# A change to a kernel

A Trainium2 kernel in raw Bass. Each change is traced through the code before it is run; then its result is given, and at the end why.

## The inputs

From the reference program:

~~~python
D_MODEL = 1024
BATCH = 1
SEQ = 512
DEPTH = 2
D_MLSTM = D_MODEL
N_MLSTM_HEADS = 4
MLSTM_HEAD_DIM = D_MLSTM // N_MLSTM_HEADS
D_CONV = D_MODEL
N_CONV_GROUPS = 8
D_MIX = D_MLSTM + D_CONV
D_IN_PROJ = 2 * D_MLSTM + 2 * D_CONV
MLSTM_CONV_K = 4
CONFORMER_CONV_K = 31
CHUNK = 128
D_FF = 4 * D_MODEL
N_ADA = 6
EPS = 1e-6
DEPTH_2 = 1
HEAD_DIM = 64
A_HEADS = 8
A_KV_HEADS = 2
IDX_HEADS = 8
IDX_DIM = 64
TOPK_MAX = 256
B_HEADS = 8
B_KV_HEADS = 2
WINDOW = 128
Q_BLOCK = 128
D_FF_2 = 4 * D_MODEL
ROPE_THETA = 10000.0
RMS_EPS = 1e-6
LN_EPS = 1e-6
A_Q = A_HEADS * HEAD_DIM
A_KV = A_KV_HEADS * HEAD_DIM
IDX_Q = IDX_HEADS * IDX_DIM
B_Q = B_HEADS * HEAD_DIM
B_KV = B_KV_HEADS * HEAD_DIM
SPLIT_SIZES = (A_Q, A_KV, A_KV, IDX_Q, IDX_DIM, IDX_HEADS, B_Q, B_KV, B_KV, D_MODEL, D_MODEL)
D_IN = sum(SPLIT_SIZES)
_drawn_inputs = setup_inputs
def setup_inputs(seed=0):
    out = dict(first_inputs(seed))
    for name, value in second_inputs(seed + 1).items():
        if name != "x":
            out[name + "_2"] = value
    return out
def setup_inputs(seed=0):
    import zlib
    import numpy as np
    out = dict(_drawn_inputs(seed))
    spreads = {}
    factors = {'b_conv_m': 4.332,
     'g_mh': 3.299,
     'b_dw': 3.629,
     'b_cn': 6.398,
     'attn_norm_w_2': 5.682,
     'idx_k_norm_w_2': 8.0,
     'idx_k_norm_b_2': 8.0,
     'sinks_2': 33.28,
     'mlp_norm_w_2': 3.331,
     'final_norm_w_2': 8.011}
    for name, (base, spread) in spreads.items():
        noise = np.random.default_rng([zlib.crc32(name.encode()), seed]).standard_normal(out[name].shape)
        drawn = base * np.exp(spread * noise) if base else spread * noise
        out[name] = __import__('jax').numpy.asarray(drawn.astype(out[name].dtype))
    for name, factor in factors.items():
        out[name] = (out[name] * factor).astype(out[name].dtype)
    return out
~~~

## The kernel

This version passes the check below. Parts that the changes do not touch are left out, as marked.

~~~python
from contextlib import ExitStack
import numpy as np
import concourse.bass as bass
from concourse import mybir
ALU = mybir.AluOpType
ACT = mybir.ActivationFunctionType
F32 = mybir.dt.float32
F32R = mybir.dt.float32r
P = 128
T = 512
D = 1024
NT = D // P
# ... lines 13 to 16 left out
EPS = 1e-6
# ... lines 18 to 60 left out
    def did(self, instruction):
        instruction.then_inc(self.sem, 1)
        self.n += 1
        return self.n
    def wait(self, n=None):
        v = self.n if n is None else n
        for register, per in self.loops:
            v = register * per + v
        self.eng.wait_ge(self.sem, v)
# ... lines 70 to 203 left out
def program(nc, w, out):
    ctx = ExitStack()
    with ctx:
# ... lines 207 to 270 left out
        x_rows = region_f[:, SA:SA + BLK * D].rearrange("p (s d) -> p s d", s=BLK)
# ... lines 272 to 282 left out
        vtok = region_f[:, SF:SF + BLK * D].rearrange("p (s c) -> p s c", s=BLK)
# ... lines 284 to 312 left out
        XT = region_f[:, SF:SF + BLK * D].rearrange("p (s d) -> p s d", s=BLK)
        out_rows = region_f[:, SA:SA + BLK * D].rearrange("p (s d) -> p s d", s=BLK)
        final_gain = region_f[:, SG:SG + D]
        squares_2 = region_f[:, SE:SE + D]
# ... lines 317 to 354 left out
        y_summed = Signal(sem("output_summed"), 2)
        cross_summed = Signal(sem("residual_products_summed"), 2)
        y_root = Signal(sem("output_root"), 2)
        y_rstd = Signal(sem("output_rstd"), 2)
        y_spread = Signal(sem("output_rstd_spread"), 2)
# ... lines 360 to 460 left out
        dve_sem = sem("vector_steps")
# ... lines 462 to 491 left out
        def wait(eng, place, signal, n):
            eng.wait_ge(signal.sem, place.value(signal, n))
        def settled(eng):
            eng.sem_inc(passed, 1)
# ... lines 496 to 510 left out
        def _(sp):
# ... lines 512 to 514 left out
            def load(plan, i, src, dst=None):
                wait_used(sp, place, plan, i - RING)
                settled(sp)
# ... lines 518 to 529 left out
            def load_ada(layer, columns, k, slot=SG, halves=(0, 1)):
                for b in halves:
                    wait(sp, place, (ada_used, ada_summed)[b], k + 1)
                    settled(sp)
# ... lines 534 to 537 left out
            def load_group(plan, i0, first, second, g, k_ada=None):
# ... lines 539 to 541 left out
                load_quad(plan, i0, lambda r, c: first(r, c), 0, (g * D, g * D + CW))
                group_ada(0)
                for p in range(2, 4):
                    load_pair(plan, i0 + 2 * p, lambda r, c: first(r, c), 0, g * D + p * CW)
                if plan is SECOND:
                    for h in range(2):
                        for c in range(NT // 2):
                            load(plan, i0 + 8 + 4 * h + c, rows_of(second(g * D + 2 * P * c, h * T)),
                                 lambda slot: whole(slot, 2 * T).rearrange("p (k c) -> p k c", k=2))
                    return
                for p in range(4):
                    load_pair(plan, i0 + 8 + 2 * p, lambda r, c: second(r, c), g * D, p * CW,
# ... lines 554 to 577 left out
            for l in range(LAYERS):
# ... lines 579 to 594 left out
                load_quad(LAYER, I_GLU, w_in, 0, (3 * D, 2 * D), first_units)
# ... lines 596 to 599 left out
                for p in range(1, 4):
                    load_pair(LAYER, I_GLU + 4 * p, w_in, 0, 3 * D + p * CW)
                    if p == 2:
                        whole_unit(7, 5)
                    load_pair(LAYER, I_GLU + 4 * p + 2, w_in, 0, 2 * D + p * CW)
# ... lines 605 to 616 left out
                for p in range(4):
                    load_pair(LAYER, I_Z + 2 * p, w_in, 0, D + p * CW)
                def w_out(r, c):
                    return w["w_out"][l, r:r + KC * P, c:c + CW]
                for p in range(4):
                    load_pair(LAYER, I_OUT + 2 * p, w_out, D, p * CW)
# ... lines 623 to 678 left out
        def _(pool):
# ... lines 680 to 688 left out
            pool.memset(eps_col, EPS).then_inc(pool_sem, 1)
# ... lines 690 to 807 left out
        def _(act):
# ... lines 809 to 835 left out
            def output_stats(place, b, slot, gain, ready, weights):
# ... lines 837 to 846 left out
                wait(act, place, y_summed, b + 1)
                deviation(place, y_totals, D, y_root)
                weights(NT - 1)
                wait(act, place, x_summed, b + 1)
                deviation(place, x_sums, D, x_root, BLK)
# ... lines 852 to 907 left out
            for s in range(BLK):
                ins = act.activation(region_f[:, SF + s * D:SF + (s + 1) * D], x_rows[:, s, :], ACT.Square,
# ... lines 910 to 912 left out
            deviation(Place(), x_sums, D, root_ready)
# ... lines 914 to 1265 left out
            def square_sums(k, s, part, signal):
                at = s % 2 * D // 2 if part.shape[1] < D else 0
# ... lines 1268 to 1290 left out
        def _(dve):
            steps = Steps(dve, dve_sem)
            pending = []
            def ada_take():
                while pending:
                    place, k, dst = pending.pop()
                    wait(dve, place, ada_cols, k + 1)
                    settled(dve)
# ... lines 1299 to 1325 left out
                pending.append((place, k, dst))
            def inverse_root(v, q, r, y, signal):
                steps.did(dve.reciprocal(y, r))
                steps.wait()
                steps.did(dve.tensor_tensor(q, v, y, ALU.mult))
                steps.wait()
                steps.did(dve.scalar_tensor_tensor(q, q, -0.5, y, ALU.mult, ALU.mult))
                steps.wait()
                dve.scalar_tensor_tensor(y, q, 1.5, y, ALU.add, ALU.mult).then_inc(signal.sem, 1)
            def refine(sums, n, count, signal, found=None):
                r, y = root[:, 0:count], inv_cols[:, 0:count]
                v, q = sums[:, 2 * P:2 * P + count], sums[:, 3 * P:3 * P + count]
                found = sums[:, 0:count] if found is None else found
                steps.did(dve.tensor_scalar(v, found, 1.0 / n, EPS, ALU.mult, ALU.add))
                inverse_root(v, q, r, y, signal)
            def normalise(place, gain, move, last_gains):
                wait(dve, place, r_ready, 1)
                def value(t):
                    if t >= 2:
                        wait(dve, place, hs_ready, t - 1)
                    dve.scalar_tensor_tensor(va[:, t % 2, :], X[:, t, :], gain(t), rb,
                                             ALU.mult, ALU.mult).then_inc(hv_ready.sem, 1)
                def low(t):
                    wait(dve, place, hh_ready, t + 1)
                    dve.scalar_tensor_tensor(tile_r(SB_, t), va[:, t % 2, :], move(t), tile_r(SA, t).bitcast(F32),
                                             ALU.add, ALU.subtract).then_inc(hs_ready.sem, 1)
                for half in (0, BLK):
                    if half:
                        last_gains()
                    value(half)
                    for t in range(half, half + BLK):
                        if t + 1 < half + BLK:
                            value(t + 1)
                        low(t)
            def residual_product(place, b, slot, gain, t):
                k = t if t >= CHAINED else min(t, 1)
                ins = dve.scalar_tensor_tensor(cross(b, k), PM[2][:], gain(t), tile(slot, t), ALU.mult, ALU.mult)
                if t >= CHAINED:
                    ins.then_inc(cross_ready.sem, 1)
                    return
                steps.did(ins)
                if t == 0:
                    return
                steps.wait()
                ins = dve.tensor_tensor(cross(b, 0), cross(b, 0), cross(b, 1), ALU.add)
                if t < CHAINED - 1:
                    steps.did(ins)
                else:
                    ins.then_inc(cross_ready.sem, 1)
            def residual_beside(place, b, t):
                if t > CHAINED:
                    wait(dve, place, cross_ready, 3 * b + t - CHAINED + 1)
                elif t:
                    steps.wait()
                steps.did(dve.tensor_copy(PM[2][:], X[:, t, :]))
            def gain_columns(b, dst):
                steps.wait()
                g = scale[:, dst * NT + CHAINED:(dst + 1) * NT]
                steps.did(dve.tensor_tensor(one_gain[:, b, :, 1], g, g, ALU.mult))
            def boundary(place, b, slot, n, gain, gain_next, move):
                sums, beside = PM[3], PB[2]
                v, q, u = (beside[:, k * BLK:(k + 1) * BLK] for k in range(3))
                by_kind = sums[:, 0:2 * BLK].rearrange("p (s k) -> p k s", k=2)
                r_out, r_x, w = inv_cols[:, 0:BLK], inv_cols[:, BLK:2 * BLK], root[:, 2 * BLK:3 * BLK]
                x0 = 8 * (b + 1)
                def scaled(t):
                    steps.did(dve.tensor_tensor(passing(t), tile(slot, t), rb_out, ALU.mult))
                def moved(t):
                    dve.scalar_tensor_tensor(X[:, t, :], passing(t), gain(t), X[:, t, :], ALU.mult,
                                             ALU.add).then_inc(x_ready.sem, 1)
                def value(t):
                    wait(dve, place, x_ready, x0 + t + 1)
                    dve.scalar_tensor_tensor(passing(t), X[:, t, :], gain_next(t), rb,
                                             ALU.mult, ALU.mult).then_inc(hv_ready.sem, 1)
                def low(t):
                    wait(dve, following, hh_ready, 8 * n + t + 1)
                    if move is not None:
                        ins = dve.scalar_tensor_tensor(tile_r(SB_, t), passing(t), move(t), tile_r(SA, t).bitcast(F32),
                                                       ALU.add, ALU.subtract)
                    else:
# ... lines 1406 to 1414 stand in the diff
                steps.wait()
                wait(dve, place, cross_summed, b + 1)
                steps.did(dve.scalar_tensor_tensor(u, PB[1][:, 0:BLK], 2.0, w, ALU.mult, ALU.add))
                steps.wait()
                steps.did(dve.tensor_tensor(u, u, r_out, ALU.mult))
                steps.wait()
                steps.did(dve.tensor_tensor(u, u, x_sums, ALU.add))
                steps.wait()
# ... lines 1423 to 1433 stand in the diff
                    value(t)
                    if t < NT - 1:
                        if t:
                            wait(dve, following, hs_ready, 8 * n + t)
                        scaled(t + 1)
                        steps.wait()
                        moved(t + 1)
                    low(t)
            def hidden(place, o0, k0):
                def low(t):
                    wait(dve, place, fh_ready, k0 + t + 1)
                    dve.tensor_tensor(tile_r(SD, t), va[:, t % 2, :], tile_r(SC, t).bitcast(F32),
                                      ALU.subtract).then_inc(fs_ready.sem, 1)
                for t in range(NT):
                    wait(dve, place, relu_ready, k0 + t + 1)
                    if t >= 2:
                        wait(dve, place, fs_ready, k0 + t - 1)
                    dve.scalar_tensor_tensor(va[:, t % 2, :], bank(o0 + t)[:], 0.0, sqt[:, t % 2, :],
                                             ALU.max, ALU.mult).then_inc(taken[(o0 + t) % 4].sem, 1)
                    if t:
                        low(t - 1)
                low(NT - 1)
            def mlp_group(place, plan, o0, k0, between=None, first=None, final=None):
                hidden(place, o0, k0)
                wait(dve, Place(place.layer), y_cleared, 1)
                settled(dve)
                for t in range(NT):
                    if between is not None and t % 2 == 0:
                        between(t // 2)
                    o = o0 + NT + t
                    if first is not None:
                        first(t)
                    wait_done(dve, place, plan, o)
                    dve.tensor_tensor(tile(SE, t), bank(o)[:], tile(SE, t), ALU.add).then_inc(taken[o % 4].sem, 1)
                    if final is not None:
                        wait_taken(dve, place, o)
                        final(t)
            def conv_pair(place, t0, taps, weight, src, dst, bias, signal, counted, begin=0, end=None, beside={}):
                end = taps if end is None else end
                steps.wait()
                for k in range(begin, end):
                    if k in beside:
                        beside[k]()
                    for t in (t0, t0 + 1):
                        wk = cols[:, weight + k * NT + t:weight + k * NT + t + 1]
                        running = PM[2 + t % 2][:]
                        sum_in = tile(dst, t) if k == begin else running
                        sum_out = tile(dst, t) if k == end - 1 else running
                        if k == 0:
                            ins = dve.tensor_scalar(sum_out, src(t, k, T), wk, bias(t), ALU.mult, ALU.add)
                        else:
                            if k > begin:
                                steps.wait(steps.n - 1 if k < taps - 1 or t == t0 else steps.n)
                            ins = dve.scalar_tensor_tensor(sum_out, src(t, k, T), wk, sum_in, ALU.mult, ALU.add)
                        if k < taps - 1:
                            steps.did(ins)
                        else:
                            ins.then_inc(signal.sem, 1)
                if end == taps:
                    wait(dve, place, signal, counted)
            def long_conv(place, t0, begin=0, end=CONV_C, beside={}):
                conv_pair(place, t0, CONV_C, V_WDW, gated, SC, lambda t: cols[:, V_BDW + t:V_BDW + t + 1], cv_ready,
                          conv_count(t0 + 1), begin, end, beside)
            def short_conv(place, t0):
                wait(dve, place, xmh_ready, t0 + 2)
                conv_pair(place, t0, CONV_M, V_WCM, xm, SF, lambda t: zero, c4_ready, t0 + 2)
            dve.wait_ge(consts.sem, 1)
            steps.did(dve.tensor_scalar(neg_ident, ident[0:HEADS, 0:HEADS], -1.0, None, ALU.mult))
            steps.did(dve.tensor_tensor(gate_pick, ident[:, 0:8], ident[:, 40:48], ALU.add))
            for at in (80, 120):
                steps.wait()
                steps.did(dve.tensor_tensor(gate_pick, gate_pick, ident[:, at:at + 8], ALU.add))
            steps.did(dve.tensor_tensor(row_pick[:], ident[:, 0:8], ident[:, 32:40], ALU.add))
            for at in (64, 96):
                steps.wait()
                steps.did(dve.tensor_tensor(row_pick[:], row_pick[:], ident[:, at:at + 8], ALU.add))
            dve.wait_ge(c_act.sem, 1)
            def take_params(place):
                wait(dve, place, cols_done, 1)
                steps.wait()
# ... lines 1514 to 1521 left out
            settled(dve)
            refine(PM[1], D, BLK, r_small, x_sums)
            take_params(Place())
            for l in range(LAYERS):
# ... lines 1526 to 1677 left out
                def floor_squares():
# ... lines 1679 to 1685 left out
                    steps.did(dve.tensor_scalar(met, met, MOST, EPS ** 0.5, ALU.min, ALU.mult))
# ... lines 1687 to 1704 left out
                settled(dve)
# ... lines 1706 to 1737 left out
                settled(dve)
# ... lines 1739 to 1984 left out
            steps.did(dve.tensor_scalar(PM[3][:, 2 * P:2 * P + BLK], square_cols(0), 1.0 / D, EPS, ALU.mult, ALU.add))
# ... lines 1986 to 2012 left out
            steps.did(dve.tensor_scalar(first_half, square_cols(1), 1.0 / D, EPS, ALU.mult, ALU.add))
# ... lines 2014 to 2017 left out
            dve.scalar_tensor_tensor(v, square_cols(2), 1.0 / D, first_half, ALU.mult, ALU.add).then_inc(final_ready.sem, 1)
# ... lines 2019 to 2022 left out
            for s in range(BLK):
                dve.scalar_tensor_tensor(out_rows[:, s, T:D], XT[:, s, T:D], final_inv[:, s:s + 1], final_gain[:, T:D],
                                         ALU.mult, ALU.mult).then_inc(out_ready[1].sem, 1)
        @block.tensor
        def _(pe):
# ... lines 2028 to 2104 left out
            def boundary(place, b):
                for t in range(CHAINED, NT):
# ... lines 2107 to 2109 left out
                    if last:
                        ins.then_inc(y_summed.sem, 1)
# ... lines 2112 to 2115 left out
                spread(PM[1], inv_cols[:, 0:BLK]).then_inc(y_spread.sem, 1)
# ... lines 2117 to 2120 left out
            def params_columns(place, l):
                wait(pe, place, params_loaded, 16 * PARAM_DMAS)
                settled(pe)
# ... lines 2124 to 2166 left out
            for l in range(LAYERS):
# ... lines 2168 to 2268 left out
                settled(pe)
# ... lines 2270 to 2616 left out
def kernel(**inputs):
# ... lines 2618 to 2626 left out
    out = nc.dram_tensor("out_x", (1, T, D), F32, kind="ExternalOutput").ap()
# ... lines 2628 to 2630 left out
~~~

## The check

Each version is built for the chip and then run in the instruction-level simulator with its race detector on. The run must end, and the outputs must be finite and agree with the reference within bounds. A version can fail by a data race, a semaphore race, a deadlock, NaN or inf, wrong values, a read of memory that it has not written, or a refusal by the build. The simulator fills memory that was never written with NaN and refuses most reads of bytes that still belong to an earlier tile. The race detector takes semaphore waits and drains, with what follows from them, as order. Queue order serves between TensorE's matmuls and transposes, except in the row-tile case below; on another engine it does not order a compute instruction's write after an earlier compute instruction's read, whatever the distance. It also counts as data races, when nothing orders them, two engines on one PSUM bank and 32-partition quadrant, reads included; two matmuls from different row tiles of one tiling mode into one bank and quadrant; and two Pool instructions in which different Q7 cores both read or both write the same 16 partitions, the cores being counted from each operand's start partition. A wait on an engine's compute instruction covers its earlier compute instructions. Most reads of SBUF or PSUM bytes last written under another tensor's name are refused, padding included.

## Change 1, to the kernel above

~~~diff
--- before.py
+++ after.py
@@ -1406,9 +1406,11 @@
                         ins = dve.tensor_tensor(tile_r(SB_, t), passing(t), tile_r(SA, t).bitcast(F32), ALU.subtract)
                     ins.then_inc(hs_ready.sem, 1)
                 following = Place(place.layer + b)
+                wait(dve, place, y_summed, b + 1)
+                settled(dve)
+                steps.did(dve.tensor_scalar(v, by_kind[:, 0, :], 1.0 / D, EPS, ALU.mult, ALU.add))
                 wait(dve, place, y_root, b + 1)
                 settled(dve)
-                steps.did(dve.tensor_scalar(v, by_kind[:, 0, :], 1.0 / D, EPS, ALU.mult, ALU.add))
                 inverse_root(v, q, root[:, 0:BLK], r_out, y_rstd)
                 wait(dve, place, y_rstd, b + 1)
                 steps.did(dve.tensor_tensor(w, by_kind[:, 1, :], r_out, ALU.mult))
@@ -1423,11 +1425,12 @@
                 dve.tensor_scalar(x_sums, u, 0.0, None, ALU.max).then_inc(x_summed.sem, 1)
                 wait(dve, place, x_summed, b + 1)
                 steps.did(dve.tensor_scalar(v, x_sums, 1.0 / D, EPS, ALU.mult, ALU.add))
-                wait(dve, place, y_spread, b + 1)
-                scaled(0)
                 wait(dve, place, x_root, b + 1)
                 settled(dve)
                 inverse_root(v, q, root[:, BLK:2 * BLK], r_x, x_rstd)
+                wait(dve, place, y_spread, b + 1)
+                scaled(0)
+                steps.wait()
                 moved(0)
                 wait(dve, place, x_spread, b + 1)
                 for t in range(NT):
~~~

### Trace

1. The diff, hunk by hunk.
- Hunk 1, in VectorE's `boundary`: the `tensor_scalar` that writes `v` (PB[2], PSUM) from `by_kind[:, 0, :]` (PM[3]) moves above `wait(dve, place, y_root, b + 1)`. A new `wait(dve, place, y_summed, b + 1)` and one more `settled(dve)` go in front of it.
- Hunk 2: `wait y_spread` and `scaled(0)` move below the second `inverse_root` (signal `x_rstd`). A `steps.wait()` is added before `moved(0)`.

2. Is the moved read of PM[3] ordered after its writer? TensorE's `boundary` raises it inside its loop with `ins.then_inc(y_summed.sem, 1)` under `if last:`. ScalarE waits on the same count, `wait(act, place, y_summed, b + 1)`. The signal is `Signal(..., 2)`, so the values run 1, 2 for b = 0, 1 in the first layer and continue in later layers. VectorE uses the same expression with its own `place`, as it does for `y_root`. The increment sits on the matmul itself, so the read after write is closed.

3. Who else touches that bank right after `y_summed`? ScalarE runs `wait(act, place, y_summed, b + 1)` and then `deviation(place, y_totals, D, y_root)`. `y_summed` comes from TensorE, and TensorE writes only PSUM. The sums it announces therefore live in PSUM.
- `inverse_root` computes `y = 1/r` from `r = root[:, 0:BLK]` and refines it with `y * (1.5 - 0.5 * v * y * y)`. This only works when `r` is about sqrt(v).
- `v` is `by_kind[:, 0, :] / D + EPS`, so `deviation` takes its root from the same totals.
- `by_kind` is `sums[:, 0:2 * BLK]` of PM[3], viewed as `p k s`.

The definition of `y_totals` and the body of `deviation` are left out. The printed lines still show ScalarE consuming the TensorE sums directly after the wait, with no printed copy in between. The second call passes `x_sums`, the very operand VectorE uses for its second `v`, which supports the same pairing for the first call.

4. Order in the passing code. With b = 0: TensorE raises `y_summed` to 1, ScalarE reads the totals and raises `y_root` to 1, and VectorE passes `wait y_root` and only then reads PM[3]. The two readers were kept apart by `y_root`.

5. Order after the change. With b = 0, `y_summed` reaching 1 releases ScalarE and VectorE together. VectorE reads `by_kind[:, 0, :]` across all 128 partitions. Does anything order this read with ScalarE's read?
- `steps.did` increments `dve_sem`, and no printed ScalarE line waits on it.
- `settled` is only `eng.sem_inc(passed, 1)`, a sequencer increment.
- `wait y_root` now comes after the read.

Nothing orders the two. The Trainium skill, "PSUM — Partial Sum Buffer", states that two engines on one bank and quadrant collide, a ScalarE read against a VectorE read included, even on disjoint columns. The check counts such a pair as a data race. It recurs at b = 1 and in every later layer.

6. The write of `v` into PB[2] also comes earlier. Its previous users are not all printed; VectorE's own ones in the earlier `boundary` are covered by `steps.wait()`. Its reader is `dve.tensor_tensor(q, v, y, ALU.mult)`, after `steps.did(reciprocal)` and `steps.wait()`, which waits for the full count including `v`. That dependency holds.

7. The extra `settled(dve)`. It adds one to `passed` per boundary. No printed line waits on `passed`, so no failure follows from what is printed.

8. Hunk 2: `scaled(0)` writes `passing(0)` from `tile(slot, 0)` and `rb_out`. It is still behind `wait y_spread`. `moved(0)` reads `passing(0)`. Earlier, the waits inside `inverse_root` covered that read; now the added `steps.wait()` does it.

9. Does `inverse_root` running before `y_spread` overwrite what TensorE spreads? TensorE reads `inv_cols[:, 0:BLK]` in `spread(PM[1], ...)`. VectorE writes `r_x = inv_cols[:, BLK:2 * BLK]`, which is disjoint, and `v` and `q` in PB[2], a different tile from PM[1]. The body of `spread` is left out.

10. Deadlock? `x_root` needs `x_summed`, which is raised above the wait. `y_spread` needs the first inverse root, which is already issued. VectorE's move adds no cycle. If `rb_out` is PM[1], the later `scaled(0)` could overlap the x spread on TensorE, and that target is not printed. Any such conflict would also be a data race, and it would come later than step 5.

11. Weighing. The first fault met is the unordered pair on PM[3] at the first boundary: ScalarE's `deviation` and VectorE's moved `tensor_scalar`, both released by `y_summed`. The detector judges by order rather than timing, so it does not depend on the schedule. The remaining doubt is whether `y_totals` is an SBUF copy. The forecast is a data race through a PSUM bank conflict.

Verdict before the run: it fails with a data race (chance of passing: 10 in 100).

### Result

The version failed with a data race.

~~~text
PsumBankConflict: PSUM bank conflict (core 0): DVE READ(side3) and the earlier Activation READ(side3) both use PSUM bank 7, partitions 0-31, and nothing orders them: the earlier instruction is Activation instruction #327 and engine DVE is only synchronized with Activation instructions through #325.
Prior Instruction I-3045 : ACT Activation wait:S[output_summed]>=1 out=[dt.float32@root_set:[[128, 128], [1, 4]]] in=[dt.float32@side3_set:[[512, 128], [2, 4]], dt.float32@small_set+2:[[64, 128], [1, 1]], 0.0009765625, 0] func=ActivationFunctionType.Sqrt  update:S[output_root]++1
Current Instruction I-6202 : DVE TensorScalarPtr out=[dt.float32@product2_set:[[512, 128], [1, 4]]] in=[dt.float32@side3_set:[[512, 128], [2, 4]], 0.0009765625, 0.000001] op0=AluOpType.mult reverse0=False op1=AluOpType.add reverse1=False apply_transpose=False is_tensor_scalar_addr=False is_scalar_tensor_tensor=False is_tensor_tensor_scan=False negate_second_output=False  update:S[vector_steps]++1
~~~

## Trying a fix

Step 5 of the trace found this. DVE I-6202, the moved `tensor_scalar`, and ACT I-3045, the root in `deviation`, both read side3_set, bank 7; DVE knows Activation only through #325, not #327. A repair can order the two reads. Raising a signal on the moved read, for ScalarE to await, keeps `v` ahead of `y_root`.

~~~diff
--- before.py
+++ after.py
@@ -354,4 +354,5 @@
         cross_ready = Signal(sem("residual_products"), 2 * 3)
         y_summed = Signal(sem("output_summed"), 2)
+        y_scanned = Signal(sem("output_scanned"), 2)
         cross_summed = Signal(sem("residual_products_summed"), 2)
         y_root = Signal(sem("output_root"), 2)
@@ -845,5 +846,5 @@
                         weights(t)
                 square_root_next()
-                wait(act, place, y_summed, b + 1)
+                wait(act, place, y_scanned, b + 1)
                 deviation(place, y_totals, D, y_root)
                 weights(NT - 1)
@@ -1409,5 +1410,6 @@
                 wait(dve, place, y_summed, b + 1)
                 settled(dve)
-                steps.did(dve.tensor_scalar(v, by_kind[:, 0, :], 1.0 / D, EPS, ALU.mult, ALU.add))
+                dve.tensor_scalar(v, by_kind[:, 0, :], 1.0 / D, EPS, ALU.mult,
+                                  ALU.add).then_inc(y_scanned.sem, 1)
                 wait(dve, place, y_root, b + 1)
                 settled(dve)
~~~

The order becomes TensorE's sums, VectorE's read, ScalarE's root, then VectorE's second read after `y_root`. One increment per boundary matches the count of 2 per layer, and each `y_root` wait keeps increments apart. The wait on the reciprocal still covers `v`. Risks are a left-out dependence of VectorE on ScalarE before the boundary, an earlier user of PB[2], the extra semaphore, and a fault in the second hunk. These look smaller than the closed fault. Chance of passing: 78 in 100.

The patched version passed the check.

The run bears out the cure: ScalarE's root now waits for VectorE's read, and the second read of PM[3] still follows `y_root`. It was not run on a chip. The second hunk passed together with the rest. Given up is the overlap of VectorE's `v` with ScalarE's root, and the root now waits for VectorE to reach the boundary. Moving the read back behind `y_root` would also order the two.

## Why change 1 failed

The rule is in the Trainium skill, "PSUM — Partial Sum Buffer": two engines must not touch one bank and quadrant at once, reads against reads included. In the original kernel the `tensor_scalar` stood behind `wait(dve, place, y_root, b + 1)`, and the Sqrt itself raises that signal.

A chip would be harmed when the reads overlap (not run): that page reports a `PSUM_COLLISION` error, status 1004, and mostly wrong data for colliding readers.

The trace in hindsight. Step 5 decided it and holds. Step 3 rested on left-out lines, the definition of `y_totals` and the body of `deviation`; the message settles the doubt of step 11, since the Sqrt reads PSUM directly. Step 2 took the matmul under `ins` from left-out lines, and steps 6, 7, 9 and 10 also leaned on unprinted ones. The patched version keeps the early write of `v`, the extra `settled(dve)` and the later `scaled(0)`, and passes, so the check flags nothing in what steps 6, 7 and 10 left open.

To carry over. When a PSUM read is moved to wait on the producer's signal instead of a later one, check which other engine the same signal releases onto that bank. The old wait may have been what kept two readers of one bank and quadrant apart.
